# A change to a kernel

A Trainium2 kernel in raw Bass. Each change is traced through the code before it is run; then its result is given, and at the end why.

## The inputs

From the reference program:

~~~python
D_MODEL = 1024
BATCH = 1
SEQ = 1024
DEPTH = 2
DEC_BATCH = 8
DEC_SEQ = 1
PAST_LEN = 4096
PAGE_SIZE = 128
HEAD_DIM = 64
ROT_DIM = HEAD_DIM // 4
ROPE_THETA = 500000.0
DILATED_GROUPS = ((128, 1), (512, 4), (2048, 16))
N_GROUPS_A = len(DILATED_GROUPS)
N_HEADS_A = D_MODEL // HEAD_DIM
N_HEADS_B = D_MODEL // HEAD_DIM
N_KV_HEADS_B = 2
GQA_B = N_HEADS_B // N_KV_HEADS_B
WINDOW_B = 128
BLOCK_B = 128
D_FF = 2816
CONV_W = 3
N_MIXERS = 2
N_LAYERS_A = (DEPTH + 1) // 2
N_LAYERS_B = DEPTH // 2
ALPHA = (2.0 * DEPTH) ** 0.25
BETA = (8.0 * DEPTH) ** -0.25
LN_EPS = 1e-5
NEG_INF = -1e30
SCALE = 1.0 / math.sqrt(HEAD_DIM)
kernel_name = "hybrid_dilated_swa_sink_convffn_step"
~~~

The reference program's inputs, by name, type and shape:

~~~text
x_prompt: float32 [1, 1024, 1024]
x_sample: float32 [8, 1, 1024]
cache_a1: float32 [1, 8, 2, 128, 16, 64]
cache_a2: float32 [1, 8, 2, 512, 16, 64]
cache_a3: float32 [1, 8, 2, 2048, 16, 64]
cache_b: float32 [1, 8, 2, 128, 2, 64]
state_ffn: float32 [2, 8, 2, 2816]
w_qkv_a: float32 [1, 1024, 9216]
w_o_a: float32 [1, 1024, 1024]
w_qkv_b: float32 [1, 1024, 1280]
b_qkv_b: float32 [1, 1280]
sinks_b: float32 [1, 16]
w_o_b: float32 [1, 1024, 1024]
b_o_b: float32 [1, 1024]
w_up: float32 [2, 1024, 5632]
conv_w: float32 [2, 3, 2816]
conv_b: float32 [2, 2816]
w_down: float32 [2, 2816, 1024]
ln_g: float32 [2, 2, 1024]
ln_b: float32 [2, 2, 1024]
~~~

## The kernel

This version passes the check below. Parts that the changes do not touch are left out, as marked.

~~~python
import math
from contextlib import ExitStack
import numpy as np
import concourse.bass as bass
from concourse import mybir
F32 = mybir.dt.float32
F32R = mybir.dt.float32r
ALU = mybir.AluOpType
ACT = mybir.ActivationFunctionType
AX_X = mybir.AxisListType.X
P = 128
D = 1024
SEQ = 1024
NS = 8
T = SEQ + NS
PAST = 4096
HD = 64
# ... lines 18 to 21 left out
NG = len(GROUPS)
DIL = [d for _, d in GROUPS]
# ... lines 24 to 26 left out
DFF = 2816
# ... lines 28 to 31 left out
KT = D // P
PAIRS = NH // 2
QT = SEQ // P
FT = DFF // P
CHUNKS = ((0, 352), (352, 352), (704, T - 704))
NCH = len(CHUNKS)
CW = 352
KEYS = 128
def f32(ap):
    return ap.bitcast(F32)
def need(eng, sem, count):
    if isinstance(count, int) and count <= 0:
        return
    eng.wait_ge(sem, count)
# ... lines 46 to 63 left out
    pe.matmul(out, w_hi, x_hi, start=first, stop=False)
    pe.matmul(out, w_hi, x_lo, start=False, stop=False)
    return pe.matmul(out, w_lo, x_hi, start=False, stop=last)
# ... lines 67 to 99 left out
def mixer_a(nc, x_hi, x_lo, dram, s_roll):
    ctx = ExitStack()
    sems = []
    with ctx:
        def sb(name, shape, dt=F32):
            return ctx.enter_context(nc.sbuf_tensor("a_" + name, shape, dt))
        def ps(name):
            return ctx.enter_context(nc.psum_tensor("a_" + name, [P, 512], F32))
        def sem(name):
            return semaphore(nc, "a_" + name, sems)
        raw = sb("raw", [P, 2, KT, P])
        v = sb("v", [P, QT, P])
        vt = sb("vt", [P, T])
# ... lines 113 to 117 left out
        ev = sb("ev", [P, 2, CW])
        rot = sb("rot", [P, CW])
        qp = sb("qp", [P, 2, CW])
        sp = sb("sp", [P, 2, 2, 2, 2 * P])
# ... lines 122 to 135 left out
        with ExitStack() as lent:
            def sb_lent(name, shape, dt=F32R):
                return lent.enter_context(nc.sbuf_tensor("a_" + name, shape, dt))
            w_hi = sb_lent("w_hi", [P, 2, KT, P])
            w_lo = sb_lent("w_lo", [P, 2, KT, P])
# ... lines 141 to 149 left out
        pv_bank = ps("pv")
# ... lines 151 to 153 left out
        w_in = [sem("w_in0"), sem("w_in1")]
        s_whi, s_wlo, s_gemm, s_evac = (sem(x) for x in ("whi", "wlo", "gemm", "evac"))
        s_shuf, s_t1, s_t2, s_qp, s_kq = (sem(x) for x in ("shuf", "t1", "t2", "qp", "kq"))
        kq_out = [sem("kq_out0"), sem("kq_out1")]
        s_vout, s_vtr, s_vev = (sem(x) for x in ("vout", "vtr", "vev"))
        s_scores, s_masked, s_probs, s_ptr, s_pt, s_pv, s_oev = (
# ... lines 160 to 165 left out
        s_dmin, s_dexp, s_dstep, s_dnorm, s_dtr, s_dpts, s_dn, s_dfin, s_dpn, s_dom, s_dot = (
            sem("d_" + x) for x in ("min", "exp", "step", "norm", "tr", "pts", "dn", "fin", "pn", "om", "ot"))
        k_unit = units_kv[:, 8]
        ring = [units_kv[:, k] for k in (9, 10, 11, 12)] + [raw[:, 0]]
# ... lines 170 to 177 left out
        vs = flat[:, 0:192].rearrange("p (g m s) -> p g m s", g=NG, m=PAIRS)
# ... lines 179 to 189 left out
        pts = vt[:, 0:768].rearrange("p (h g r) -> p h g r", h=2, g=NG)
        flat_qp = qp[:, :, :].rearrange("p a b -> p (a b)")
        pn = flat_qp[:, 0:192].rearrange("p (g m s) -> p g m s", g=NG, m=PAIRS)
        ot, ot2 = (flat_qp[:, a:a + 64].rearrange("p (m s) -> p m s", m=PAIRS) for a in (192, 256))
        om = cos[:, 0:D]
# ... lines 195 to 235 left out
        def fetch_stats(queue, q, arrived, *which):
            need(queue, s_stout, q * 16)
            for w in which:
                src = dram["st_scr"][w * 48:(w + 1) * 48, :].rearrange("(g h j) i -> g (h j i)", g=NG, h=2)
# ... lines 240 to 256 left out
        def _(sp_e):
# ... lines 258 to 279 left out
            def load_value(i):
# ... lines 281 to 301 left out
                src = dram[f"cache{g}"][b, 1].rearrange("(k s) f -> k s f", s=DIL[g])[:, 0, :]
# ... lines 303 to 356 left out
        def _(act):
# ... lines 358 to 387 left out
            def evacuate_o(u):
# ... lines 389 to 394 left out
                src = pv_bank[:, 0:2 * P].rearrange("p (i q) -> p i q", i=2)
# ... lines 396 to 536 left out
        def _(dve):
# ... lines 538 to 661 left out
            def ordered(ins):
                nd[0] += 1
                ins.then_inc(s_dstep, 1)
                dve.wait_ge(s_dstep, nd[0])
# ... lines 666 to 733 left out
        def _(pe):
# ... lines 735 to 780 left out
            def weigh_values(u):
# ... lines 782 to 786 left out
                for j in range(2):
                    need(pe, s_pt, 2 * u + j + 1)
                    b0 = first_key(u, j) // P
                    for b in range(b0, 2):
                        kt = 2 * s + j - 1 + b
# ... lines 792 to 934 left out
DOWN_PIECES = (8, 8, 6)
FFN_BLOCKS = UP_BLOCKS + KT * len(DOWN_PIECES)
N_BLOCKS = NCH * (KT + FFN_BLOCKS)
N_STAGES = 2 * NCH
RING = 3
# ... lines 940 to 972 left out
    for stage in range(N_STAGES - 1):
# ... lines 974 to 976 left out
def mixer_b_constants(zb):
    views, at = {}, 0
    flat = zb[:, :, :].rearrange("p m c -> p (m c)")
    for name, size in (("cos", T), ("sin", T), ("mask", 2 * P), ("ident", P), ("nsink", NH), ("bias", 2 + PAIRS)):
# ... lines 981 to 992 stand in the diff
        def sem(name):
# ... lines 994 to 1001 stand in the diff
        sq = sb("sq", [P, 2, CW])
        sums = sb("sums", [P, CW])
        sums2 = sb("sums2", [P, 2, CW])
        rstd = sb("rstd", [P, CW])
        gbuf = sb("gbuf", [P, 2, CW + 2])
        acc = sb("acc", [P, 3, CW])
# ... lines 1008 to 1015 left out
        s_const, s_bias, s_ohi, s_olo, s_set, s_next = (sem(x) for x in ("const", "bias", "ohi", "olo", "set", "next"))
        o_in = [sem(f"o_in{i}") for i in range(4)]
        w_in = [sem(f"w_in{i}") for i in range(RING)]
        s_whi, s_blk = sem("whi"), sem("blk")
        s_wlo = [sem("wlo_pool"), sem("wlo_dve")]
        s_ze, s_zx, s_z, s_add, s_rows = (sem(x) for x in ("ze", "zx", "z", "add", "rows"))
        s_gev, s_hist, s_save, s_cv, s_conv, s_silu, s_mul, s_hhi, s_hlo = (
            sem(x) for x in ("gev", "hist", "save", "cv", "conv", "silu", "mul", "hhi", "hlo"))
        s_mean, s_zc, s_sq, s_red, s_var, s_sd, s_rstd, s_norm, s_xhi, s_y, s_yodd, s_ln, s_out = (
# ... lines 1025 to 1030 stand in the diff
            return banks[z_index(kind, c, m) % 6] if kind == "o" else z_bank[m % 2]
        def before_in_bank(kind, c, m):
# ... lines 1033 to 1050 left out
                    yield tile
        def stored(stage):
# ... lines 1053 to 1061 stand in the diff
        def two(ap, k, n):
            return ap[:, 2 * k:2 * k + 2, 0:n]
# ... lines 1064 to 1066 left out
        def _(sp):
            def source(kind, m, j):
# ... lines 1069 to 1072 left out
                if kind == "p":
                    return dram["w_b"][AHEAD[m]]
# ... lines 1075 to 1081 stand in the diff
            def load_w(b):
# ... lines 1083 to 1098 stand in the diff
                if kind == "o" and m == 5 and c + 1 < NCH:
                    for q in range(4):
                        load_o(c + 1, q)
                if stored(stage_of("d", c - 1)) and kind == "g" and m == 14:
# ... lines 1103 to 1107 left out
            if not final:
                views = mixer_b_constants(zb)
                sp.wait_ge(s_blk, N_BLOCKS)
                for part, name in (("cos", "cos"), ("sin", "sin"), ("mask", "mask_b"), ("ident", "ident"), ("bias", "bias_b")):
                    sp.dma_start(views[part], dram[name]).then_inc(s_next, 16)
                sp.dma_start(views["nsink"], dram["sinks"].partition_broadcast(P)).then_inc(s_next, 16)
            need(sp, s_save, NCH * FT)
            sp.dma_start(dram["gT"][layer], gtail[:, :, :]).then_inc(s_out, 16)
# ... lines 1116 to 1122 left out
            need(sp, s_out, 16 * (1 + NCH - 1 + KT // 2 if final else 1))
            if not final:
                sp.wait_ge(s_next, 16 * 6)
        @block.scalar
# ... lines 1127 to 1138 stand in the diff
                need(act, s_blk, b)
                act.activation(out_bank("o", c, m)[:, 0:n], out_bank("o", c, m)[:, 0:n], ACT.Identity,
                               bias=bias[:, m:m + 1]).then_inc(s_ze, 1)
            def silu(c, m):
                n = CHUNKS[c][1]
                act.wait_ge(s_conv, unit(c, m) + 1)
                act.activation(acc[:, unit(c, m) % 3, 0:n], acc[:, unit(c, m) % 3, 0:n], ACT.Silu).then_inc(s_silu, 1)
# ... lines 1146 to 1152 stand in the diff
                need(act, s_conv, unit(c, m) - 1)
                need(act, s_save, unit(c, m) - 1)
                act.copy(gbuf[:, m % 2, 2:2 + n], g_bank[m % 2][:, 0:n]).then_inc(s_gev, 1)
            def squares(stage, k):
# ... lines 1157 to 1162 left out
                else:
                    if stage == N_STAGES - 1 and k == 2:
                        act.wait_ge(s_hlo, NCH * FT)
# ... lines 1166 to 1172 left out
            def high_x(stage, k):
                (off, n), part = CHUNKS[stage % NCH], stage // NCH
                act.wait_ge(s_norm, 4 * stage + k + 1)
                for m in (2 * k, 2 * k + 1):
                    if stored(stage) and stage == N_STAGES - 1 and m % 2:
                        continue
                    if stored(stage):
                        act.activation(z[stage % 2][:, m, 0:n], z[stage % 2][:, m, 0:n], ACT.Identity,
                                       scale=ln[:, part, 0, m:m + 1], bias=ln[:, part, 1, m:m + 1]).then_inc(s_y, 1)
                    else:
                        act.activation(x_hi[:, m, off:off + n], z[stage % 2][:, m, 0:n], ACT.Identity,
                                       scale=ln[:, part, 0, m:m + 1], bias=ln[:, part, 1, m:m + 1]).then_inc(s_xhi, 1)
            def norm(stage, what, k):
                if what == "square":
                    squares(stage, k)
                if what == "dev":
# ... lines 1189 to 1203 stand in the diff
                if kind == "o" and m == 6 and c + 1 < NCH:
                    for q in range(4):
                        split_o(c + 1, q)
# ... lines 1207 to 1224 left out
        def _(pool):
            pool.memset(hist[:, :, :], 0.0).then_inc(s_set, 1)
            pool.memset(mean_w[:, :], 1.0 / D).then_inc(s_set, 1)
# ... lines 1228 to 1234 stand in the diff
                if m == 0:
                    return
# ... lines 1237 to 1243 left out
                first = z[zp][:, 0, 0:n] if m == 1 else sums[:, 0:n]
                pool.tensor_tensor(sums[:, 0:n], first, z[zp][:, m, 0:n], ALU.add).then_inc(s_add, 1)
# ... lines 1246 to 1252 stand in the diff
                if what == "affine" and stored(stage) and stage == N_STAGES - 1:
                    m = 2 * k + 1
                    pool.wait_ge(s_norm, 4 * stage + k + 1)
                    pool.tensor_scalar(z[zp][:, m, 0:n], z[zp][:, m, 0:n], ln[:, part, 0, m:m + 1],
                                       ln[:, part, 1, m:m + 1], ALU.mult, ALU.add).then_inc(s_yodd, 1)
                if what == "affine" and not stored(stage):
                    for m in (2 * k, 2 * k + 1):
# ... lines 1260 to 1273 stand in the diff
                if b % 2 == 0 and N_BLOCKS <= b + 2 < n_blocks:
                    split(b + 2)
                if kind == "g":
                    if c == 0 and m == 0:
                        pool.wait_ge(s_set, 1)
                    if c > 0:
                        pool.wait_ge(s_save, unit(c - 1, m) + 1)
                    need(pool, s_conv, unit(c, m) - 1)
                    pool.tensor_copy(gbuf[:, m % 2, 0:2], hist[:, m, :]).then_inc(s_hist, 1)
                if kind == "u":
                    n = CHUNKS[c][1]
                    pool.wait_ge(s_gev, unit(c, m) + 1)
                    pool.wait_ge(s_hist, unit(c, m) + 1)
# ... lines 1287 to 1299 left out
                norm(N_STAGES - 1, what, k)
        @block.vector
# ... lines 1302 to 1313 stand in the diff
                stage = stage_of(kind, c)
                dst = z[stage % 2][:, m, 0:n]
                if m % 2 == 0 and stage >= 2:
                    if stored(stage - 2):
# ... lines 1318 to 1325 left out
                dve.scalar_tensor_tensor(out=bank, in0=f32(x_hi[:, m, off:off + n]), scalar=ALPHA,
                                         in1=bank, op0=ALU.mult, op1=ALU.add).then_inc(s_zx, 1)
# ... lines 1328 to 1335 left out
            def convolve(c, m):
# ... lines 1337 to 1343 left out
                if c == NCH - 1:
                    ins = dve.scalar_tensor_tensor(out=acc[:, unit(c, m) % 3, k:n], in0=gbuf[:, mp, 2 + k:2 + n], scalar=tap(m, 2),
                                                   in1=state[:, m, 0, :], op0=ALU.mult, op1=ALU.add)
                chain(c, m, 0, ins)
                ins = dve.scalar_tensor_tensor(out=a, in0=gbuf[:, mp, 1:1 + k], scalar=tap(m, 1), in1=a,
# ... lines 1349 to 1400 left out
            def sample_rows():
# ... lines 1402 to 1405 left out
                dve.tensor_tensor(old, old, taps_of(3), ALU.add)
                dve.tensor_tensor(new, new, taps_of(1), ALU.mult).then_inc(s_rows, 1)
# ... lines 1408 to 1419 stand in the diff
                        split_o(c + 1, q)
# ... lines 1421 to 1439 left out
        def _(pe):
# ... lines 1441 to 1455 stand in the diff
                    need(pe, s_gev, unit(c, m) - 1)
                    if c == 0 and m < 2:
                        pe.wait_ge(s_z, NCH * KT - 6 + m + 1)
                    return g_bank[m % 2], x_hi[:, :, off:off + n], x_lo[:, :, off:off + n]
                if kind == "u":
# ... lines 1461 to 1463 left out
                    return u_bank[m % 2], x_hi[:, :, off:off + n], x_lo[:, :, off:off + n]
                k0, nk = KT * j, DOWN_PIECES[j]
                if m == 0:
# ... lines 1467 to 1481 stand in the diff
                                   first and kt == 0, last_block and kt == nk - 1)
# ... lines 1483 to 1489 stand in the diff
                        pe.wait_ge(s_z, N_STAGES * KT - 1 + c)
                    for kt in range(KT):
                        cols = slice(kt * P, (kt + 1) * P)
                        last = product(pe, banks[2 * i + c][:, 0:n], w_hi[:, wp, cols], w_lo[:, wp, cols],
# ... lines 1494 to 1515 left out
            for b in range(N_BLOCKS, n_blocks):
                project_ahead(b)
# ... lines 1518 to 1524 stand in the diff
        def sb(name, shape, dt=F32):
            return ctx.enter_context(nc.sbuf_tensor("b_" + name, shape, dt))
        def sem(name):
            return semaphore(nc, "b_" + name, sems)
# ... lines 1529 to 1547 stand in the diff
        es = sb("es", [P, 3, 2, 2])
# ... lines 1549 to 1553 left out
        vs = sb("d_vs", [P, NS])
        probs = sb("d_probs", [P, 2, KEYS + 1])
        diag = sb("d_diag", [P, P])
        sel_h = sb("d_sel_h", [P, P])
# ... lines 1558 to 1577 stand in the diff
        s_shuf, s_t1, s_t2, s_qp, s_rhi, s_rlo = (sem(x) for x in ("shuf", "t1", "t2", "qp", "rhi", "rlo"))
        r_out = [sem("r_out0"), sem("r_out1")]
        s_vout, s_vtr, s_vev = (sem(x) for x in ("vout", "vtr", "vev"))
        (s_scores, s_masked, s_min, s_shift, s_probs, s_es, s_den, s_rden, s_normed, s_ptr, s_pt, s_pv,
# ... lines 1582 to 1587 stand in the diff
        NBLK = 2 + PAIRS
        PER = QT // 2
        NSTEP = PAIRS * PER
        K, Q0, V = range(3)
        WEIGHTS = AHEAD + tuple(range(3, NBLK))
        FIRST = ((V, 2), (K, 2), (Q0, 2), (3, 0), (3, 1), (3, 2))
# ... lines 1594 to 1599 stand in the diff
        def slot(b):
# ... lines 1601 to 1621 left out
            return None if c is None else c + 3
# ... lines 1623 to 1628 stand in the diff
        ctx.callback(clear, nc, sems)
        block = ctx.enter_context(nc.Block())
        @block.sync
        def _(sp_e):
            def load(b):
                need(sp_e, s_wlo, b - 4)
                sp_e.dma_start(raw[:, slot(b)], dram["w_b"][WEIGHTS[b]]).then_inc(w_in[slot(b)], 16)
            def store(r):
                off, width, n = tokens(r)
                need(sp_e, s_qp, r + 1)
# ... lines 1639 to 1650 stand in the diff
                sp_e.dma_start(dst, src).then_inc(s_dcon, 16)
            for r in (2, 4):
                store(r)
            sp_e.wait_ge(s_vout, 16)
            sp_e.dma_start(vs[:, :], dram["vT_b"][:, SEQ:T]).then_inc(s_dvs, 16)
            def cached_keys():
                sp_e.wait_ge(s_wlo, NBLK - 3)
                sp_e.dma_start(kd, dram["k_dec1"][:, :, 0, :].rearrange("b d k -> d b k")).then_inc(s_dk, 16)
            def body(s):
# ... lines 1660 to 1665 stand in the diff
                    store_o(n - 1)
# ... lines 1667 to 1683 stand in the diff
                    act.wait_ge(s_gemm, 1)
                src = (v_bank + gb)[ch]
                act.activation(vt[:, off:off + width], src[:, 0:width], ACT.Identity, bias=bias[:, AHEAD[V]:AHEAD[V] + 1]).then_inc(s_vt, 1)
            def evacuate(r):
                off, width, n = tokens(r)
                b = WEIGHTS[TURNS[r][0]]
                src = banks[HELD[r]] if r < 4 else gb[(r - 3) % 2]
# ... lines 1691 to 1695 left out
            def high(r):
# ... lines 1697 to 1706 left out
                act.copy(place(r, k_hi, q_hi), qp[:, r % 2, 0:n]).then_inc(s_rhi, 1)
            def turned_probs(s):
                for i in range(2):
# ... lines 1710 to 1712 left out
                    act.copy(pt[s % 2][:, i, c0:], pt_bank[i][:, c0:]).then_inc(s_pt, 1)
# ... lines 1714 to 1722 stand in the diff
                    w0 = first_key(s, i)
                    for h in range(2):
                        act.activation(sp[:, s % 3, i, h, w0:], sp[:, s % 3, i, h, w0:], ACT.Exp,
# ... lines 1726 to 1744 left out
            act.copy(v[:, 0:4].rearrange("p a b c -> p (a b c)"), v_bank[0][:, :]).then_inc(s_vev, 1)
            for r in (7, 8):
                high(r)
            def body(s):
# ... lines 1749 to 1751 left out
                if 0 <= s - 3:
# ... lines 1753 to 1758 stand in the diff
                        act.wait_ge(s_vtr, 2)
                        act.copy(v[:, 4:8].rearrange("p a b c -> p (a b c)"), v_bank[1][:, :]).then_inc(s_vev, 1)
                    if j == 1 and n + 5 < NBLK:
# ... lines 1762 to 1770 left out
                if s == NSTEP:
                    act.wait_ge(s_dtr, 1)
                    act.copy(pts, gemm_bank[:, 0:2 * P].rearrange("p (h c) -> p h c", h=2)).then_inc(s_dpts, 1)
            steps(body)
        @block.gpsimd
        def _(pool):
            def split(b):
# ... lines 1778 to 1783 stand in the diff
                pool.tensor_tensor(t2[:, 0:width], ev[:, r % 2, 0:width], cos[:, off:off + width],
# ... lines 1785 to 1789 left out
                pool.tensor_tensor(qp[:, r % 2, 0:width], rot[:, 0:width], t2[:, 0:width], ALU.add).then_inc(s_qp, 1)
# ... lines 1791 to 1798 left out
            def low(r):
# ... lines 1800 to 1802 left out
                pool.tensor_tensor(place(r, k_lo, q_lo), qp[:, r % 2, 0:n], f32(place(r, k_hi, q_hi)),
                                   ALU.subtract).then_inc(s_rlo, 1)
# ... lines 1805 to 1811 left out
            def body(s):
                if lowered(s) is not None:
# ... lines 1814 to 1819 stand in the diff
            steps(body)
        @block.vector
        def _(dve):
            swap = [i ^ (ROT // 2) if i < ROT else i for i in range(32)]
            def split(b):
                need(dve, s_whi, b - 2)
                dve.tensor_tensor(w_lo[:, slot(b)], raw[:, slot(b)], f32(w_hi[:, slot(b)]), ALU.subtract).then_inc(s_wlo, 1)
            def rotate(r):
# ... lines 1828 to 1830 left out
                dve.stream_shuffle(rot[:, 0:width], ev[:, r % 2, 0:width], mask=swap).then_inc(s_shuf, 1)
                need(dve, s_shuf, r + 1)
                dve.tensor_tensor(rot[:, 0:width], rot[:, 0:width], sin[:, off:off + width], ALU.mult).then_inc(s_t1, 1)
            def rotate_early(r):
                rotate(r)
                width = tokens(r)[1]
# ... lines 1837 to 1845 stand in the diff
                        need(dve, s_scores, 4 * s + 3 + h)
                        dve.tensor_tensor_reduce(out=sp[:, s % 3, i, h, w0:],
# ... lines 1848 to 1854 left out
                dve.tensor_tensor(ts[:, s % 3], nm[:, s % 3], sink, ALU.subtract).then_inc(s_shift, 1)
            def invert(s):
                need(dve, s_probs, 4 * s + 4)
                need(dve, s_es, s + 1)
                dve.tensor_tensor(den[:, s % 3], den[:, s % 3], es[:, s % 3], ALU.add).then_inc(s_den, 1)
# ... lines 1860 to 1876 left out
            def ordered(ins):
                nd[0] += 1
                ins.then_inc(s_dstep, 1)
                dve.wait_ge(s_dstep, nd[0])
# ... lines 1881 to 1901 left out
            def own_heads():
# ... lines 1903 to 1909 stand in the diff
                                             axis=AX_X)
# ... lines 1911 to 1922 stand in the diff
                    mask_scores(s)
# ... lines 1924 to 1926 left out
                if 0 <= s - 1 < NSTEP:
# ... lines 1928 to 1933 stand in the diff
                    normalise()
# ... lines 1935 to 1939 left out
        def _(pe):
# ... lines 1941 to 1954 left out
            def part(n, j):
# ... lines 1956 to 1982 left out
            def transpose_probs(s):
                for i in range(2):
                    need(pe, s_normed, 4 * s + 2 * i + 2)
                    need(pe, s_pt, 2 * (s - 1) + i + 1)
                    for b in range(first_key(s, i) // P, 2):
                        for h in range(2):
                            c = (2 * b + h) * P
                            last = pe.transpose(pt_bank[i][:, c:c + P], sp[:, s % 3, i, h, b * P:(b + 1) * P],
                                                ident[:, :])
# ... lines 1992 to 1998 stand in the diff
                    need(pe, s_pt, 2 * s + i + 1)
                    b0 = first_key(s, i) // P
                    for b in range(b0, 2):
# ... lines 2002 to 2008 stand in the diff
            def key_products():
# ... lines 2010 to 2071 left out
def roll_pieces(dram, it):
    pieces = []
    for g, rows in ((2, 8), (1, 1), (0, 1), (3, 1)):
        src, dst = (dram["cache_b"], dram["roll_b"]) if g == 3 else (dram[f"cache{g}"], dram[f"roll{g}"])
# ... lines 2076 to 2089 left out
def build(nc, dram):
    x_hi = nc.alloc_sbuf_tensor("x_hi", [P, KT, T], F32R)
    x_lo = nc.alloc_sbuf_tensor("x_lo", [P, KT, T], F32R)
    s_roll = nc.alloc_semaphore("rolled")
    mixer_a(nc, x_hi, x_lo, dram, s_roll)
# ... lines 2095 to 2105 stand in the diff
            sp.wait_ge(s_roll, 16 * ROLLS)
# ... lines 2107 to 2127 left out
        for part in (0, 32):
# ... lines 2129 to 2171 left out
    for layer, w_o in enumerate((w_o_a[0], w_o_b)):
# ... lines 2173 to 2188 left out
def kernel(**inputs):
# ... lines 2190 to 2193 left out
    dram = {k: nc.dram_tensor(k, v.shape, F32, kind="ExternalInput").ap() for k, v in ins.items()}
    dram.update({k: nc.dram_tensor(k, s, F32, kind="ExternalOutput").ap() for k, s in OUTPUTS.items()})
    dram.update({k: nc.dram_tensor(k, s, F32, kind="Internal").ap() for k, s in SCRATCH.items()})
# ... lines 2197 to 2214 left out
~~~

## The check

Each version is built for the chip and then run in the instruction-level simulator with its race detector on. The run must end, and the outputs must be finite and agree with the reference within bounds. A version can fail by a data race, a semaphore race, a deadlock, NaN or inf, wrong values, a read of memory that it has not written, or a refusal by the build. The simulator fills memory that was never written with NaN and refuses most reads of bytes that still belong to an earlier tile.

## Change 1, to the kernel above

~~~diff
--- before.py
+++ after.py
@@ -981,12 +981,14 @@
         views[name] = flat[:, at:at + size]
         at += size
     return views
-def trunk(nc, x_hi, x_lo, banks, ring, zb, dram, layer):
+def trunk(nc, x_hi, x_lo, banks, ring, zb, o_first, s_stored, dram, layer):
     ctx = ExitStack()
     sems = []
     final = layer == 1
     slots = trunk_slots(layer)
     n_blocks = len(slots)
+    ready = RING if layer == 1 else 0
+    staged = 1 if layer == 1 else 0
     with ctx:
         def sb(name, shape, dt=F32):
             return ctx.enter_context(nc.sbuf_tensor(f"t{layer}_" + name, shape, dt))
@@ -994,8 +996,8 @@
             return semaphore(nc, f"t{layer}_" + name, sems)
         g_bank, u_bank, z_bank, mean_bank, var_bank = banks[0:2], banks[2:4], banks[4:6], banks[6], banks[7]
         biased = layer == 1
-        h_hi = sb("h_hi", [P, FT, CW], F32R)
-        h_lo = sb("h_lo", [P, FT, CW], F32R)
+        h_hi = (o_first[0], sb("h_hi", [P, FT - KT, CW], F32R))
+        h_lo = (o_first[1], sb("h_lo", [P, FT - KT, CW], F32R))
         raw, w_hi, w_lo = ring
         z = [zb, sb("z", [P, KT, CW])]
         sq2 = sb("sq2", [P, 2, CW])
@@ -1025,6 +1027,12 @@
             sem(x) for x in ("mean", "zc", "sq", "red", "var", "sd", "rstd", "norm", "xhi", "y", "yodd", "lnd", "out"))
         def unit(c, m):
             return FT * c + m
+        def hidden(parts, m, n):
+            return parts[0][:, m, 0:n] if m < KT else parts[1][:, m - KT, 0:n]
+        def prepared(parity):
+            return len(range(parity, ready, 2))
+        def lowered(b):
+            return b // 2 + 1 - prepared(b % 2)
         def z_index(kind, c, m):
             return KT * stage_of(kind, c) + m
         def out_bank(kind, c, m):
@@ -1053,9 +1061,9 @@
             return final and stage >= NCH
         def o_part(c, q):
             n = CHUNKS[c][1]
-            stage = (h_hi, h_lo)[q // 2][:, 16 + 2 * (q % 2):18 + 2 * (q % 2), 0:n]
-            a = 8 * (c % 2) + 2 * q
-            return f32(stage), h_hi[:, a:a + 2, 0:n], h_lo[:, a:a + 2, 0:n]
+            stage = (h_hi, h_lo)[q // 2][1][:, KT + 2 * (q % 2):KT + 2 + 2 * (q % 2), 0:n]
+            pair = slice(2 * q, 2 * q + 2)
+            return f32(stage), h_hi[c % 2][:, pair, 0:n], h_lo[c % 2][:, pair, 0:n]
         def squared(stage, k, n):
             buf = (acc, sq2)[k - 2] if stage == N_STAGES - 1 and k > 1 else sq
             return buf[:, 0:2, 0:n]
@@ -1075,7 +1083,9 @@
                 return dram["w_down"][3 * m + j]
             def load_o(c, q):
                 off, n = CHUNKS[c]
-                need(sp, s_olo, 4 * (c - 1) + q + 1)
+                need(sp, s_olo, 4 * (c - 1 - staged) + q + 1)
+                if staged and c == 1 and q == 0:
+                    sp.wait_ge(s_stored, 16 * 3)
                 sp.dma_start(o_part(c, q)[0],
                              dram["o_scr"].rearrange("(m p) t -> p m t", p=P)[:, 2 * q:2 * q + 2, off:off + n]
                              ).then_inc(o_in[q], 16)
@@ -1083,16 +1093,18 @@
                 kind, c, m, j = slots[b]
                 n = pieces(b) * P
                 if b >= RING:
-                    need(sp, s_wlo[b % 2 if RING % 2 == 0 else 1 - b % 2], (b - RING) // 2 + 1)
+                    need(sp, s_wlo[(b - RING) % 2], lowered(b - RING))
                 sp.dma_start(raw[:, b % RING, 0:n], source(kind, m, j)[:, 0:n]).then_inc(w_in[b % RING], 16)
-            load_w(0)
-            for q in range(4):
-                load_o(0, q)
+            if not staged:
+                load_w(0)
+                for q in range(4):
+                    load_o(0, q)
             if biased:
                 sp.dma_start(bias[:, :], dram["bias_o"]).then_inc(s_bias, 16)
             for b in range(1, n_blocks):
                 kind, c, m, j = slots[b]
-                load_w(b)
+                if b >= ready:
+                    load_w(b)
                 if b == 3:
                     for dst, name in ((state[:, :, :, :], "state"), (taps[:, :, :], "taps"), (ln[:, :, :, :], "ln")):
                         sp.dma_start(dst, dram[name][layer]).then_inc(s_const, 16)
@@ -1127,12 +1139,12 @@
         def _(act):
             def split(b):
                 cols = slice(0, pieces(b) * P)
-                act.wait_ge(w_in[b % RING], 16 * (b // RING + 1))
+                act.wait_ge(w_in[b % RING], 16 * (b // RING + 1 - ready // RING))
                 need(act, s_blk, b - RING + 1)
                 act.copy(w_hi[:, b % RING, cols], raw[:, b % RING, cols]).then_inc(s_whi, 1)
             def split_o(c, q):
                 src, hi, _ = o_part(c, q)
-                act.wait_ge(o_in[q], 16 * (c + 1))
+                act.wait_ge(o_in[q], 16 * (c + 1 - staged))
                 act.copy(hi, src).then_inc(s_ohi, 1)
             def add_bias(b, c, m):
                 n = CHUNKS[c][1]
@@ -1146,7 +1158,7 @@
             def high_h(c, m):
                 n = CHUNKS[c][1]
                 act.wait_ge(s_mul, unit(c, m) + 1)
-                act.copy(h_hi[:, m, 0:n], acc[:, unit(c, m) % 3, 0:n]).then_inc(s_hhi, 1)
+                act.copy(hidden(h_hi, m, n), acc[:, unit(c, m) % 3, 0:n]).then_inc(s_hhi, 1)
             def gate_rows(b, c, m):
                 n = CHUNKS[c][1]
                 act.wait_ge(s_blk, b)
@@ -1189,15 +1201,16 @@
                     deviation(stage)
                 if what == "high":
                     high_x(stage, k)
-            split(0)
-            for q in range(4):
-                split_o(0, q)
-            split(1)
+            if not staged:
+                split(0)
+                for q in range(4):
+                    split_o(0, q)
+                split(1)
             if biased:
                 act.wait_ge(s_bias, 16)
             for b in range(n_blocks):
                 kind, c, m, j = slots[b]
-                if b + 2 < n_blocks:
+                if ready <= b + 2 < n_blocks:
                     split(b + 2)
                 if biased and tile_before(b) and tile_before(b)[0] == "o":
                     add_bias(b, *tile_before(b)[1:])
@@ -1228,7 +1241,7 @@
             pool.memset(eps[:, :], LN_EPS).then_inc(s_set, 1)
             def split(b):
                 cols = slice(0, pieces(b) * P)
-                pool.wait_ge(s_whi, b + 1)
+                pool.wait_ge(s_whi, b + 1 - ready)
                 pool.tensor_tensor(w_lo[:, b % RING, cols], raw[:, b % RING, cols],
                                    f32(w_hi[:, b % RING, cols]), ALU.subtract).then_inc(s_wlo[0], 1)
             def add_z(kind, c, m):
@@ -1246,7 +1259,7 @@
             def low_h(c, m):
                 n = CHUNKS[c][1]
                 pool.wait_ge(s_hhi, unit(c, m) + 1)
-                pool.tensor_tensor(h_lo[:, m, 0:n], acc[:, unit(c, m) % 3, 0:n], f32(h_hi[:, m, 0:n]),
+                pool.tensor_tensor(hidden(h_lo, m, n), acc[:, unit(c, m) % 3, 0:n], f32(hidden(h_hi, m, n)),
                                    ALU.subtract).then_inc(s_hlo, 1)
             def norm(stage, what, k):
                 n, zp, part = CHUNKS[stage % NCH][1], stage % 2, stage // NCH
@@ -1260,14 +1273,15 @@
                         pool.wait_ge(s_xhi, KT * stage + m + 1)
                         pool.tensor_scalar(z[zp][:, m, 0:n], z[zp][:, m, 0:n], ln[:, part, 0, m:m + 1],
                                            ln[:, part, 1, m:m + 1], ALU.mult, ALU.add).then_inc(s_y, 1)
-            split(0)
+            if not ready:
+                split(0)
             for b in range(n_blocks):
                 kind, c, m, j = slots[b]
                 if kind == "g" and m > 1:
                     low_h(c, m - 2)
                 if kind == "d" and m == 0 and j == 0:
                     low_h(c, FT - 2)
-                if b % 2 == 0 and b + 2 < N_BLOCKS:
+                if b % 2 == 0 and ready <= b + 2 < N_BLOCKS:
                     split(b + 2)
                 for tile in tile_due(b):
                     add_z(*tile)
@@ -1302,12 +1316,12 @@
         def _(dve):
             def split(b):
                 cols = slice(0, pieces(b) * P)
-                dve.wait_ge(s_whi, b + 1)
+                dve.wait_ge(s_whi, b + 1 - ready)
                 dve.tensor_tensor(w_lo[:, b % RING, cols], raw[:, b % RING, cols],
                                   f32(w_hi[:, b % RING, cols]), ALU.subtract).then_inc(s_wlo[1], 1)
             def split_o(c, q):
                 src, hi, lo = o_part(c, q)
-                dve.wait_ge(s_ohi, 4 * c + q + 1)
+                dve.wait_ge(s_ohi, 4 * (c - staged) + q + 1)
                 dve.tensor_tensor(lo, src, f32(hi), ALU.subtract).then_inc(s_olo, 1)
             def residual(kind, c, m):
                 zi, (off, n) = z_index(kind, c, m), CHUNKS[c]
@@ -1408,12 +1422,13 @@
                 dve.wait_ge(s_rows, 2)
                 dve.tensor_tensor(old, old, new, ALU.add).then_inc(s_rows, 1)
                 dve.wait_ge(s_rows, 3)
-            for q in range(4):
-                split_o(0, q)
-            split(1)
+            if not staged:
+                for q in range(4):
+                    split_o(0, q)
+                split(1)
             for b in range(n_blocks):
                 kind, c, m, j = slots[b]
-                if b % 2 == 1 and b + 2 < n_blocks:
+                if b % 2 == 1 and ready <= b + 2 < n_blocks:
                     split(b + 2)
                 if kind == "o" and m == 6 and c + 1 < NCH:
                     for q in range(4):
@@ -1441,15 +1456,16 @@
             def keep_busy(n):
                 for _ in range(n):
                     pe.matmul(var_bank[:, 0:CW], x_hi[:, 0, 0:P], x_hi[:, 1, 0:CW], start=True, stop=True)
-            keep_busy(30)
+            if not staged:
+                keep_busy(30)
             def operands(b):
                 kind, c, m, j = slots[b]
                 off, n = CHUNKS[c]
                 if kind == "o":
                     if m == 0 and c > 0:
-                        pe.wait_ge(s_olo, 4 * c + 4)
+                        pe.wait_ge(s_olo, 4 * (c - staged) + 4)
                     need(pe, s_z, before_in_bank(kind, c, m) + 1)
-                    return out_bank(kind, c, m), h_hi[:, 8 * (c % 2):8 * (c % 2) + 8, 0:n], h_lo[:, 8 * (c % 2):8 * (c % 2) + 8, 0:n]
+                    return out_bank(kind, c, m), h_hi[c % 2][:, 0:KT, 0:n], h_lo[c % 2][:, 0:KT, 0:n]
                 if kind == "g":
                     if m == 0:
                         pe.wait_ge(s_ln, 4 * (c + 1))
@@ -1467,15 +1483,16 @@
                     pe.wait_ge(s_hlo, FT * c + k0 + nk)
                 if j == 0:
                     need(pe, s_z, before_in_bank(kind, c, m) + 1)
-                return z_bank[m % 2], h_hi[:, k0:k0 + nk, 0:n], h_lo[:, k0:k0 + nk, 0:n]
+                part, a = (0, 0) if j == 0 else (1, k0 - KT)
+                return z_bank[m % 2], h_hi[part][:, a:a + nk, 0:n], h_lo[part][:, a:a + nk, 0:n]
             def multiply(b):
                 kind, c, m, j = slots[b]
                 n, nk, wp = CHUNKS[c][1], pieces(b), b % RING
                 first, last_block = kind != "d" or j == 0, kind != "d" or j == 2
-                pe.wait_ge(s_wlo[b % 2], b // 2 + 1)
+                need(pe, s_wlo[b % 2], lowered(b))
                 out, xh, xl = operands(b)
                 for kt in range(nk):
-                    if b == 0 and kt % 2 == 0:
+                    if b == 0 and kt % 2 == 0 and not staged:
                         pe.wait_ge(s_olo, kt // 2 + 1)
                     cols = slice(kt * P, (kt + 1) * P)
                     last = product(pe, out[:, 0:n], w_hi[:, wp, cols], w_lo[:, wp, cols], xh[:, kt], xl[:, kt],
@@ -1483,7 +1500,7 @@
                 last.then_inc(s_blk, 1)
             def project_ahead(b):
                 i, wp = slots[b][2], b % RING
-                pe.wait_ge(s_wlo[b % 2], b // 2 + 1)
+                pe.wait_ge(s_wlo[b % 2], lowered(b))
                 for c in range(2):
                     off, n = CHUNKS[c]
                     if i == 2:
@@ -1518,7 +1535,7 @@
             if final:
                 for what, k in LAST:
                     norm(N_STAGES - 1, what)
-def mixer_b(nc, x_hi, x_lo, banks, ring, zb, dram):
+def mixer_b(nc, x_hi, x_lo, banks, ring, zb, o_first, s_stored, dram):
     ctx = ExitStack()
     sems = []
     with ctx:
@@ -1529,19 +1546,21 @@
         raw, w_hi, w_lo = ring
         views = mixer_b_constants(zb)
         cos, sin, mask, ident, nsink, bias = (views[name] for name in ("cos", "sin", "mask", "ident", "nsink", "bias"))
+        o = sb("o", [P, 2, SEQ - CW])
+        ot = sb("d_ot", [P, PAIRS, NS])
+        o_hi, o_lo = o_first
         k_hi = sb("k_hi", [P, SEQ], F32R)
         k_lo = sb("k_lo", [P, SEQ], F32R)
         q_hi = sb("q_hi", [P, 3, SEQ], F32R)
         q_lo = sb("q_lo", [P, 3, SEQ], F32R)
         v = sb("v", [P, QT, NKV_B, HD])
-        vt = sb("vt", [P, T])
         ev = sb("ev", [P, 2, CW])
         rot = sb("rot", [P, CW])
         t2 = sb("t2", [P, CW])
         qp = sb("qp", [P, 2, CW])
         sp = sb("sp", [P, 3, 2, 2, 2 * P])
+        vt = sp[:, 1:3].rearrange("p a b c d -> p (a b c d)")[:, 0:T]
         pt = [sb(f"pt{i}", [P, 2, 4 * P]) for i in range(2)]
-        o = sb("o", [P, 2, SEQ])
         nm0 = sb("nm0", [P, 3, 2, 2])
         nm = sb("nm", [P, 3, 2, 2])
         ts = sb("ts", [P, 3, 2, 2])
@@ -1558,20 +1577,18 @@
         own = sb("d_own", [P, PAIRS, 4])
         own_x = sb("d_own_x", [P, 2, PAIRS, 4])
         dn = sb("d_dn", [P, 2, PAIRS, 4])
-        pn = sb("d_pn", [P, PAIRS, NS])
+        pn, ot2 = (t2[:, a:a + PAIRS * NS].rearrange("p (m s) -> p m s", m=PAIRS) for a in (0, PAIRS * NS))
         om2 = sb("d_om2", [P, 2, HD])
-        ot = sb("d_ot", [P, PAIRS, NS])
-        ot2 = sb("d_ot2", [P, PAIRS, NS])
         sink = sb("d_sink", [P, 1])
         dsm = sb("d_small", [P, 4, 2])
         nmx, dden, dts, des = (dsm[:, k, :] for k in range(4))
         kd = raw[:, 0, :].rearrange("p (b k) -> p b k", b=NS)
-        om, pts = (sb(name, [P, 2, P])[:, :, :] for name in ("d_om", "d_pts"))
+        flat_ev = ev[:, :, :].rearrange("p a b -> p (a b)")
+        om, pts = (flat_ev[:, a:a + 2 * P].rearrange("p (h c) -> p h c", h=2) for a in (0, 2 * P))
         kc = KEYS + 1
         gb = banks[6:8]
         gemm_bank = gb[0]
         s_bank, pt_bank, v_bank = banks[0:2], banks[2:4], banks[4:6]
-        pv_bank = v_bank[0]
         s_prep, s_vt = sem("prep"), sem("vt")
         w_in = [sem("w_in0"), sem("w_in1")]
         s_whi, s_wlo, s_gemm, s_evac = (sem(x) for x in ("whi", "wlo", "gemm", "evac"))
@@ -1582,6 +1599,7 @@
          s_oev) = (sem(x) for x in ("scores", "masked", "min", "shift", "probs", "es", "den", "rden",
                                     "normed", "ptr", "pt", "pv", "oev"))
         o_out = [sem("o_out0"), sem("o_out1")]
+        s_low = sem("low_o")
         (s_dcon, s_dk, s_dvs, s_dz, s_dkey, s_dmin, s_dexp, s_des, s_dstep, s_dnorm, s_dtr, s_dpts, s_dn, s_dval, s_dom,
          s_dfin, s_dot) = (sem("d_" + x) for x in ("con", "k", "vs", "z", "key", "min", "exp", "es", "step", "norm", "tr", "pts",
                                                    "dn", "val", "om", "fin", "ot"))
@@ -1594,6 +1612,8 @@
         LEAD = len(FIRST)
         TURNS = [(K, 0), (Q0, 0), (K, 1), (Q0, 1), (K, 2), (Q0, 2)] + [(b, ch) for b in range(3, NBLK) for ch in range(3)]
         HELD = (0, 2, 1, 3)
+        PREPARED = {18: 2, 23: 1, 26: 0}
+        SPLIT_AFTER = 3
         READY = (2, 4, 6, 6)
         EARLY = 9
         PART = 3 * 3 * KT // PER
@@ -1623,6 +1643,11 @@
         def lowered(s):
             c = projected(s - 2)
             return None if c is None else c + 3
+        def weighed(s):
+            return v_bank[s % 2][:, 0:2 * P]
+        def lows_by(s):
+            n, j = divmod(s, PER)
+            return 2 * n + min(j + 1, 2) if s >= 0 else 0
         def steps(body):
             for s in range(NSTEP + 3):
                 body(s)
@@ -1639,12 +1664,16 @@
                 sp_e.dma_start(dram["kT_b"][:, off:off + width], qp[:, r % 2, 0:width]).then_inc(r_out[r % 2], 16)
             def store_o(n):
                 need(sp_e, s_oev, PER * (n + 1))
-                sp_e.dma_start(dram["o_scr"][n * P:(n + 1) * P, 0:SEQ], o[:, n % 2, :]).then_inc(o_out[n % 2], 16)
+                sp_e.dma_start(dram["o_scr"][n * P:(n + 1) * P, CW:SEQ], o[:, n % 2, :]
+                               ).then_inc(o_out[n % 2] if n < PAIRS - 2 else s_stored, 16)
+            def prepare(b):
+                need(sp_e, s_wlo, NBLK - 4 if b == RING - 1 else NBLK - 3 + RING - 1 - b)
+                sp_e.dma_start(raw[:, 1], dram["w_o1"][b]).then_inc(w_in[1], 16)
             load(3)
             load(4)
             store(0)
             sp_e.wait_ge(s_vt, 3)
-            sp_e.dma_start(dram["vT_b"], vt[:, :]).then_inc(s_vout, 16)
+            sp_e.dma_start(dram["vT_b"], vt).then_inc(s_vout, 16)
             for dst, src in ((vb, dram["cache_b"][:, 1].rearrange("b k f -> k b f")), (diag[:, :], dram["diag1"]),
                              (sel_h[:, :], dram["sel_h"]), (own[:, :, :], dram["own"]), (own_x[:, :, :, :], dram["own_x"]),
                              (sink[:, :], dram["sink_rows"])):
@@ -1660,6 +1689,8 @@
                 n, j = divmod(s, PER)
                 if s == NSTEP - 9:
                     cached_keys()
+                if s in PREPARED:
+                    prepare(PREPARED[s])
                 if j == 0 and n + 5 < NBLK and s < NSTEP:
                     load(n + 5)
                 if j == 3 and n >= 1:
@@ -1667,17 +1698,20 @@
             steps(body)
             store_o(PAIRS - 1)
             sp_e.wait_ge(s_dot, 1)
-            sp_e.dma_start(dram["o_scr"].rearrange("(m p) s -> p m s", p=P)[:, :, SEQ:T], ot[:, :, :]).then_inc(s_dot, 16)
+            sp_e.dma_start(dram["o_scr"].rearrange("(m p) s -> p m s", p=P)[:, :, SEQ:T], ot[:, :, :]).then_inc(s_stored, 16)
             for i in range(2):
-                sp_e.wait_ge(o_out[i], 16 * PAIRS // 2)
+                sp_e.wait_ge(o_out[i], 16 * (PAIRS // 2 - 1))
             sp_e.wait_ge(r_out[0], 16 * len([r for r in range(0, len(TURNS), 2) if is_key(r)]))
-            sp_e.wait_ge(s_dot, 17)
         @block.scalar
         def _(act):
             def split(b):
                 act.wait_ge(w_in[slot(b)], 16 * ((b - 3) // 2 + 1))
                 act.wait_ge(s_gemm, b - 1 if b < 5 else 3 * (b - 3))
                 act.copy(w_hi[:, slot(b)], raw[:, slot(b)]).then_inc(s_whi, 1)
+            def prepare(b):
+                act.wait_ge(w_in[1], 16 * (3 + RING - b))
+                act.wait_ge(s_gemm, (LEAD + 3 * (PAIRS - 2), LEAD + 3 * (PAIRS - 3), 1)[b])
+                act.copy(w_hi[:, b], raw[:, 1]).then_inc(s_whi, 1)
             def evacuate_v(ch):
                 off, width = CHUNKS[ch]
                 if ch == 2:
@@ -1714,9 +1748,15 @@
             def evacuate_o(s):
                 n, j = divmod(s, PER)
                 need(act, s_pv, 2 * s + 2)
-                if j == 0:
+                src, a, b = weighed(s), 2 * j * P, 2 * (j + 1) * P
+                if j < 2:
+                    last = act.copy(o_hi[:, n, a:min(b, CW)], src[:, 0:min(b, CW) - a])
+                if j == 1:
                     need(act, o_out[n % 2], 16 * (n // 2))
-                act.copy(o[:, n % 2, 2 * j * P:2 * (j + 1) * P], pv_bank[:, 0:2 * P]).then_inc(s_oev, 1)
+                if j > 0:
+                    first = max(a, CW)
+                    last = act.copy(o[:, n % 2, first - CW:b - CW], src[:, first - a:])
+                last.then_inc(s_oev, 1)
             def exponentials(s):
                 need(act, s_min, s + 1)
                 for i in range(2):
@@ -1753,6 +1793,8 @@
                     evacuate_o(s - 3)
                 if lowered(s) is not None:
                     high(lowered(s))
+                if s - SPLIT_AFTER in PREPARED:
+                    prepare(PREPARED[s - SPLIT_AFTER])
                 if s < NSTEP:
                     exponentials(s)
                     if s == 0:
@@ -1778,6 +1820,9 @@
                 need(pool, s_whi, b - 2)
                 need(pool, s_wlo, b - 3)
                 pool.tensor_tensor(w_lo[:, slot(b)], raw[:, slot(b)], f32(w_hi[:, slot(b)]), ALU.subtract).then_inc(s_wlo, 1)
+            def prepare(b):
+                pool.wait_ge(s_whi, NBLK - 3 + RING - b)
+                pool.tensor_tensor(w_lo[:, b], raw[:, 1], f32(w_hi[:, b]), ALU.subtract).then_inc(s_wlo, 1)
             def rotate(r):
                 off, width, n = tokens(r)
                 need(pool, s_evac, r + 1)
@@ -1814,6 +1859,8 @@
                     low(lowered(s))
                 if rotated(s) is not None:
                     rotate(rotated(s))
+                if s - SPLIT_AFTER in PREPARED:
+                    prepare(PREPARED[s - SPLIT_AFTER])
                 n, j = divmod(s, PER)
                 if s < NSTEP and j == 1 and n + 5 < NBLK:
                     split(n + 5)
@@ -1837,9 +1884,18 @@
                 need(dve, s_t1, r + 1)
                 need(dve, s_t2, r + 1)
                 dve.tensor_tensor(qp[:, r % 2, 0:width], rot[:, 0:width], qp[:, r % 2, 0:width], ALU.add).then_inc(s_qp, 1)
+            def low_o(s):
+                n, j = divmod(s, PER)
+                if j > 1:
+                    return
+                a, b = 2 * j * P, min(2 * (j + 1) * P, CW)
+                dve.wait_ge(s_oev, s + 1)
+                dve.tensor_tensor(o_lo[:, n, a:b], weighed(s)[:, 0:b - a], f32(o_hi[:, n, a:b]), ALU.subtract).then_inc(s_low, 1)
             def mask_scores(s):
                 n, j = divmod(s, PER)
                 need(dve, s_ptr, 2 * (s - 2))
+                if s == 1:
+                    dve.wait_ge(s_vout, 16)
                 for i in range(2):
                     w0 = first_key(s, i)
                     for h in range(2):
@@ -1903,7 +1959,7 @@
                 dve.wait_ge(s_dval, 1)
                 for half in range(2):
                     last = dve.tensor_tensor(om[:, half], gemm_bank[:, 2 * P + half * P:3 * P + half * P], diag[:, :], ALU.mult)
-                dve.tensor_copy(pn[:, :, :].rearrange("p m s -> p (m s)"), gemm_bank[:, 0:PAIRS * NS])
+                dve.tensor_copy(t2[:, 0:PAIRS * NS], gemm_bank[:, 0:PAIRS * NS])
                 ordered(last)
                 for half in range(2):
                     last = dve.tensor_reduce(om2[:, half, :], om[:, half].rearrange("p (k d) -> p d k", k=NKV_B), op=ALU.add,
@@ -1911,12 +1967,12 @@
                 last.then_inc(s_dom, 1)
                 dve.wait_ge(s_dvs, 16)
                 dve.wait_ge(s_dom, 1)
-                ordered(dve.tensor_tensor(ot2[:, :, :], pn[:, :, :], vs[:, :].unsqueeze(1).broadcast_to((P, PAIRS, NS)),
+                ordered(dve.tensor_tensor(ot2, pn, vs[:, :].unsqueeze(1).broadcast_to((P, PAIRS, NS)),
                                           ALU.mult))
             def finish_samples():
                 dve.wait_ge(s_dfin, 1)
                 src = gemm_bank[:, PAIRS * NS:2 * PAIRS * NS].rearrange("p (m s) -> p m s", s=NS)
-                dve.tensor_tensor(ot[:, :, :], src, ot2[:, :, :], ALU.add).then_inc(s_dot, 1)
+                dve.tensor_tensor(ot[:, :, :], src, ot2, ALU.add).then_inc(s_dot, 1)
             def body(s):
                 n, j = divmod(s, PER)
                 if s < NSTEP:
@@ -1928,6 +1984,8 @@
                     invert(s - 1)
                 if rotated(s) is not None:
                     rotate(rotated(s))
+                if 0 <= s - 3:
+                    low_o(s - 3)
                 if s == NSTEP - 2:
                     smallest()
                 if s == NSTEP - 1:
@@ -1992,7 +2050,8 @@
                     last.then_inc(s_ptr, 1)
             def weigh_values(s):
                 j = s % PER
-                need(pe, s_oev, s)
+                need(pe, s_oev, s - 1)
+                need(pe, s_low, lows_by(s - 2))
                 if s == 0:
                     need(pe, s_vev, 2)
                 for i in range(2):
@@ -2002,7 +2061,7 @@
                         kt = 2 * j + i - 1 + b
                         for h in range(2):
                             c = (2 * b + h) * P
-                            last = pe.matmul(pv_bank[HD * h:HD * h + HD, P * i:P * (i + 1)], v[:, kt, h, :],
+                            last = pe.matmul(weighed(s)[HD * h:HD * h + HD, P * i:P * (i + 1)], v[:, kt, h, :],
                                              pt[s % 2][:, i, c:c + P], start=(b == b0), stop=(b == 1),
                                              tile_position=(0, HD * h))
                     last.then_inc(s_pv, 1)
@@ -2095,11 +2154,13 @@
     banks = [nc.alloc_psum_tensor(f"bank{i}", [P, 512], F32) for i in range(8)]
     ring = [nc.alloc_sbuf_tensor(name, [P, RING, KT * P], dt) for name, dt in (("raw", F32), ("w_hi", F32R), ("w_lo", F32R))]
     zb = nc.alloc_sbuf_tensor("zb", [P, KT, CW], F32)
+    o_first = [nc.alloc_sbuf_tensor(name, [P, KT, CW], F32R) for name in ("o_hi", "o_lo")]
+    s_stored = nc.alloc_semaphore("stored")
     for layer in range(2):
         if layer:
-            mixer_b(nc, x_hi, x_lo, banks, ring, zb, dram)
+            mixer_b(nc, x_hi, x_lo, banks, ring, zb, o_first, s_stored, dram)
         names = {"w_o": f"w_o{layer}", "w_up": f"w_up{layer}", "w_down": f"w_down{layer}"}
-        trunk(nc, x_hi, x_lo, banks, ring, zb, {**dram, **{k: dram[v] for k, v in names.items()}}, layer)
+        trunk(nc, x_hi, x_lo, banks, ring, zb, o_first, s_stored, {**dram, **{k: dram[v] for k, v in names.items()}}, layer)
     with nc.Block() as block:
         @block.sync
         def _(sp):
~~~

### Trace

1. Inventory, in diff order.
   - `trunk`: new arguments; `ready` and `staged` (3 and 1 in layer 1, 0 in layer 0). `h_hi`/`h_lo` become pairs: `o_first` (8 tiles) plus 14 local tiles. New helpers `hidden`, `prepared`, `lowered`; new `o_part` indexing.
   - SP, Act, Pool, DVE and PE in `trunk`: counts shifted by `ready`/`staged`; the opening loads, splits and `keep_busy` are skipped when staged.
   - `mixer_b`: `o` shrinks to [P,2,672] and, with `ot`, is allocated first. `vt` moves into `sp[:,1:3]`, `pn`/`ot2` into `t2`, `om`/`pts` into `ev`. The single PV bank becomes `weighed(s)`, alternating banks 4 and 5.
   - New `prepare` on SP, Act and Pool; new `low_o` on DVE; `s_low`, and `s_stored` held across blocks.
   - `build`: allocates `o_first` and `s_stored` after `mixer_a`.

2. Hidden-tile indexing. `hidden` sends m<8 to part 0 and m=8..21 to part 1 at 0..13. Down pieces: j=0 reads part 0; j=1 has k0=8, a=0, nk=8; j=2 has k0=16, a=8, nk=6, ending at 14. Staging tiles `KT + 2*(q%2)` are 8..11 of part 1, the old 16..19. Chunk c=1 uses part 1 tiles 0..7 and c=2 uses part 0, as the old `8*(c%2)` did. The two layouts agree.

3. Trunk ring counts in layer 1. `prepared(0)`=2 and `prepared(1)`=1, so `lowered(0..4)` = -1, 0, 0, 1, 1. PE skips waits for blocks 0..2 and at b=3 waits `s_wlo[1]`≥1. DVE's first split is b+2=3 at b=1; Pool's is 4 at b=2. Act waits `w_in[0]`≥16*(1+1-1)=16 and `s_blk`≥1 before replacing slot 0; DVE waits `s_whi`≥3+1-3=1. SP loads 3, 4, 5 with needs -1, 0, 0; those raw slots belong to the finished mixer block. At b=6, `lowered(3)`=1. Layer 0 has `prepared`=0 and gets the old numbers. `need` swallows the non-positive counts.

4. Chunks of o in the trunk. `load_o(1,q)`: need 4*(-1)+q+1≤0, none. Act waits `o_in`≥16 and DVE `s_ohi`≥q+1; PE at c=1 waits `s_olo`≥4. For c=2: need q+1, `o_in`≥32, PE at 8. Splits for c=2 overwrite `o_first`, read by PE for c=0. Act reaches that point during c=1, after waits on `s_blk` in `add_bias` and `split`; DVE follows through `s_ohi`. Ordered.

5. Can `o` and `ot`, freed when `mixer_b` leaves, be overwritten while their last stores still read them? Stores n=6, n=7 and `ot` increment `s_stored` and nothing in the mixer waits for them. `o` (5376 B) and `ot` (256 B) are the first mixer tensors; the trunk's first is `h_hi[1]` at 1408 B per tile, so the 5632 bytes are its tiles 0..3. Those are first written by `split_o(1,q)`, behind `o_in`, behind `load_o(1,·)`, behind `sp.wait_ge(s_stored, 16 * 3)`. Three DMAs times 16 is the full 48, so no partial DMA can satisfy it. That wait orders the DRAM reads too; stores 0..5 are waited at 48 on each `o_out`.

6. Weight preparation. NBLK=10. Act's waits `s_gemm`≥2 for block 3 and ≥3 for block 4 suit slots 0 and 1; `slot` itself is left out. Slot 1 then carries 4, 6, 8: 48 on `w_in[1]`. `prepare(2,1,0)` waits 64, 80, 96. SP issues at s=18, 23, 26 with `s_wlo`≥6, 8, 9: block 8 lowered, then `prepare(2)`, then `prepare(1)`. Act and Pool run at s=21, 26, 29; Pool waits `s_whi` 8, 9, 10 after seven splits. Act waits `s_gemm`≥1 (V out of slot 2), 21 (block 8: 6+15), 24 (block 9: 6+18). Cycle? SP 26 waits Pool 26, which waits Act 26, which waits SP's load at 23. `kd` stays in raw slot 0, loaded at `s_wlo`≥7, after block 9's split at s=17. No cycle appears.

7. `evacuate_o`: j=0 copies 0:256 to `o_hi`. j=1 copies 256:352 from `src[:,0:96]`, then `o` 0:160 from `src[:,96:]`. j=2 fills 160:416; j=3 fills 416:672. Only the second j=1 copy increments; the Trainium skill (PSUM) calls the ScalarE queue strict FIFO, so the earlier copy is ahead of it. `o_out` is needed at 16*(n//2), at most 48, which n=0..5 supply.

8. PSUM banks. Act reads bank s%2, then DVE reads it after `s_oev`≥s+1. PE rewrites it at s+2, needing `s_oev`≥s+1 and `lows_by(s)`. For weigh 6 that is lows_by(4)=2+1=3: steps 0, 1, 4. Weigh 0 gives 0, and `s_vev`≥2 clears both V banks first. The Trainium skill (PSUM) makes same-bank accesses by two engines a collision; these waits separate all three. `low_o` takes one PSUM input, which VectorE allows.

9. Does `low_o(s-3)` deadlock DVE? At DVE step 3 it waits for Act's evacuation 0, at Act step 3, ahead of that step's exponentials. That needs PE weigh 0, which depends on probabilities from earlier DVE steps. Mask 3 precedes `low_o` in DVE's body, so scores are not held. The last low is step 29, at s=32. No back edge shows; PE's body order is left out.

10. `vt` inside `sp` slots 1 and 2. The first writer there is `mask_scores(1)`; its added `s_vout`≥16 closes the DMA read. PE's transposes of `vt` must precede scores(1) on PE; the second batch is consumed by Act at s=0, which suits that, but the PE lines are left out. Matmuls complete in program order by the Trainium skill (TensorE), so the score semaphore would cover them.

11. `t2` and `ev` reuse. The last rotation is r=23. DVE writes `t2` and `om` after scores of pair 7, which sit behind the final high/low parts, behind `s_qp`, behind Pool's reads. Act's `pts` at s=32 follows `high(23)`, which depends on `s_qp`. 2*64≤352 and 512≤704 fit.

12. Space in `mixer_b`, bytes: x 66048, ring 36864, `zb` 11264, `o_first` 22528 = 136704. Locals `o`, `ot` 5632, k 8192, q 24576, `v` 4096, `ev` 2816, `rot` and `t2` 2816, `qp` 2816, `sp` 12288, `pt` 8192 = 71424; printed small ones about 3560. Total near 211690 against about 208 KiB. Hidden tensors (`vb` among them, possibly a view) decide; the total cannot be formed. The lending of `vt`, `om`, `pts`, `pn` looks sized to this limit, but remains a risk.

13. Weighing. No ordering fault or miscount was found. The riskiest new access is the trunk's reuse of bytes that in-flight stores of `o` read, closed by `sp.wait_ge(s_stored, 16 * 3)`. What remains is a tight space total (H) and the unseen PE transpose position (B). A pass is expected.

Verdict before the run: it passes the check (chance of passing: 78 in 100).

### Result

The version passed the check. It also gave the right result on a Trainium2 chip.

## Why change 1 passed

A near version failed with a data race:

~~~text
PsumBankConflict: PSUM bank conflict (core 0): PE WRITE(bank4) and the earlier Activation READ(bank4) both use PSUM bank 4, partitions 0-31, and nothing orders them: the earlier instruction is Activation instruction #1827 and engine PE is only synchronized with Activation instructions through #1825.
Prior Instruction I-26694 : ACT TensorCopy wait:S[b_pv]>=2 out=[dt.float32r@o_hi_set:[[2816, 128], [1, 256]]] in=[dt.float32@bank4_set:[[512, 128], [1, 256]]]  update:S[b_oev]++1
[cut]
~~~

From that version to this one:

~~~diff
--- before.py
+++ after.py
@@ -1644,6 +1644,6 @@
             c = projected(s - 2)
             return None if c is None else c + 3
-        def halves(s):
-            return v_bank[0][:, 2 * P * (s % 2):2 * P * (s % 2) + 2 * P]
+        def weighed(s):
+            return v_bank[s % 2][:, 0:2 * P]
         def lows_by(s):
             n, j = divmod(s, PER)
@@ -1749,5 +1749,5 @@
                 n, j = divmod(s, PER)
                 need(act, s_pv, 2 * s + 2)
-                src, a, b = halves(s), 2 * j * P, 2 * (j + 1) * P
+                src, a, b = weighed(s), 2 * j * P, 2 * (j + 1) * P
                 if j < 2:
                     last = act.copy(o_hi[:, n, a:min(b, CW)], src[:, 0:min(b, CW) - a])
@@ -1891,5 +1891,5 @@
                 a, b = 2 * j * P, min(2 * (j + 1) * P, CW)
                 dve.wait_ge(s_oev, s + 1)
-                dve.tensor_tensor(o_lo[:, n, a:b], halves(s)[:, 0:b - a], f32(o_hi[:, n, a:b]), ALU.subtract).then_inc(s_low, 1)
+                dve.tensor_tensor(o_lo[:, n, a:b], weighed(s)[:, 0:b - a], f32(o_hi[:, n, a:b]), ALU.subtract).then_inc(s_low, 1)
             def mask_scores(s):
                 n, j = divmod(s, PER)
@@ -2062,5 +2062,5 @@
                         for h in range(2):
                             c = (2 * b + h) * P
-                            last = pe.matmul(halves(s)[HD * h:HD * h + HD, P * i:P * (i + 1)], v[:, kt, h, :],
+                            last = pe.matmul(weighed(s)[HD * h:HD * h + HD, P * i:P * (i + 1)], v[:, kt, h, :],
                                              pt[s % 2][:, i, c:c + P], start=(b == b0), stop=(b == 1),
                                              tile_position=(0, HD * h))
~~~

The tightest place is the PV bank. The change loosens the PE wait to `need(pe, s_oev, s - 1)`, so `weigh_values(s)` may start while step s-1 is still being evacuated. That is safe only because `return v_bank[s % 2][:, 0:2 * P]` puts s-1 in the other bank; the bank reused, that of s-2, is covered by `s_oev` ≥ s-1, and by `s_low` where DVE also reads it.

The near version's `halves` kept every step in `v_bank[0]`, bank 4, and alternated only the 256 columns. Its message names an Activation copy with `S[b_pv]>=2`: `2 * s + 2` gives s=0, and the row length 2816 = 8·352 matches `o_hi`. The PE instruction is not named; it is likely `weigh_values(1)`, whose need is `s_oev` ≥ 0, no wait at all.

The rule comes from the message and the Trainium skill's PSUM page: two engines may not use one bank and quadrant at once, disjoint columns included. The kernel before the change waited `need(pe, s_oev, s)`, which held PE until the previous evacuation was done. The near version on a chip is not run; the page measures such overlaps as `PSUM_COLLISION`. The version shown gave the right result on the chip.

The trace in hindsight. Step 8 decided it: bank s%2, rewritten at s+2 behind `s_oev` ≥ s+1, with `lows_by(4)` = 3 for weigh 6.

Step 11 is false in "The last rotation is r=23" and `high(23)`: `TURNS` has 6 + 7·3 = 27 entries, so the last is r=26. The reuse argument has the same form with 26.

The other numbers recount correctly, except that the printed small tensors of step 12 add up to 3468 bytes unpadded, not about 3560, which puts its total near 211600. Step 12 left the space total open and step 10 left the PE transposes of `vt` unseen; step 9 also lacked PE's body order. The build and the clean run settle space, deadlock and the checker's view of that order.

To carry over. When a wait on a PSUM buffer's evacuation is loosened by one step so that two results alternate, check that they alternate between banks: disjoint columns of one bank still conflict when two engines use the same quadrant at once.
